# VectorE share of the depthwise convolution reworked into two alternating tap chains with a deferred per-tile merge

A Trainium2 kernel in raw Bass, reviewed for correctness before it was run.

## The reference

~~~python
import jax, jax.numpy as jnp
from jax import lax
import numpy as np
import math
D_MODEL = 1024
BATCH = 1
SEQ = 512
DEPTH = 2
N_A = DEPTH // 2
N_B = DEPTH - N_A
HEAD_DIM = 64
MEM_LEN = 256
N_MEM_HEADS = 4
MEM_WIDTH = N_MEM_HEADS * HEAD_DIM
MIX_WIDTH = D_MODEL - MEM_WIDTH
CONV_CH = MIX_WIDTH
CONV_WIDTH = 31
N_FOX_HEADS = MIX_WIDTH // HEAD_DIM
D_FF = 2816
FFN_CONV_WIDTH = 3
BLOCK_Q = 128
RMS_EPS = 1e-6
LN_EPS = 1e-5
def rmsnorm(x, g):
    xf = x.astype(jnp.float32)
    y = xf * lax.rsqrt(jnp.mean(xf * xf, axis=-1, keepdims=True) + RMS_EPS)
    return (y * g.astype(jnp.float32)).astype(x.dtype)
def layernorm(x, g, b):
    xf = x.astype(jnp.float32)
    mu = jnp.mean(xf, axis=-1, keepdims=True)
    var = jnp.mean(jnp.square(xf - mu), axis=-1, keepdims=True)
    y = (xf - mu) * lax.rsqrt(var + LN_EPS)
    return (y * g.astype(jnp.float32) + b.astype(jnp.float32)).astype(x.dtype)
def causal_dwconv(x, w, b):
    width, ch = w.shape
    y = lax.conv_general_dilated(
        x, w[:, None, :].astype(x.dtype), window_strides=(1,),
        padding=((width - 1, 0),), dimension_numbers=("NWC", "WIO", "NWC"),
        feature_group_count=ch)
    return y + b
def conformer_conv(u, b_glu, w_dw, b_dw, ln_g, ln_b):
    u = u + b_glu
    a, gate = jnp.split(u, 2, axis=-1)
    v = a * jax.nn.sigmoid(gate)
    v = causal_dwconv(v, w_dw, b_dw)
    v = layernorm(v, ln_g, ln_b)
    return jax.nn.silu(v)
def memory_attention(q, mem_k, mem_v):
    b, s, _ = q.shape
    qh = q.reshape(b, s, N_MEM_HEADS, HEAD_DIM)
    kh = mem_k.reshape(b, -1, N_MEM_HEADS, HEAD_DIM)
    vh = mem_v.reshape(b, -1, N_MEM_HEADS, HEAD_DIM)
    logits = jnp.einsum("bshd,bmhd->bhsm", qh, kh).astype(jnp.float32) * (HEAD_DIM ** -0.5)
    p = jax.nn.softmax(logits, axis=-1).astype(vh.dtype)
    o = jnp.einsum("bhsm,bmhd->bshd", p, vh)
    return o.reshape(b, s, MEM_WIDTH)
def forgetting_attention(q, k, v, cum_logf):
    b, s, h, dh = q.shape
    scale = dh ** -0.5
    outs = []
    for i in range(s // BLOCK_Q):
        q0 = i * BLOCK_Q
        kend = q0 + BLOCK_Q
        qb = q[:, q0:kend]
        kb = k[:, :kend]
        vb = v[:, :kend]
        logits = jnp.einsum("bqhd,bkhd->bhqk", qb, kb).astype(jnp.float32) * scale
        logits = logits + cum_logf[:, :, q0:kend, None] - cum_logf[:, :, None, :kend]
        qpos = q0 + jnp.arange(BLOCK_Q)
        kpos = jnp.arange(kend)
        logits = jnp.where(kpos[None, :] <= qpos[:, None], logits, -jnp.inf)
        p = jax.nn.softmax(logits, axis=-1).astype(vb.dtype)
        outs.append(jnp.einsum("bhqk,bkhd->bqhd", p, vb))
    return jnp.concatenate(outs, axis=1)
def conv_ffn(h, w_up, w_dw, b_dw, w_down):
    u = h @ w_up
    u = causal_dwconv(u, w_dw, b_dw)
    gate, val = jnp.split(u, 2, axis=-1)
    return (jax.nn.silu(gate) * val) @ w_down
def first_inputs(seed: int = 0) -> dict:
    key = jax.random.key(seed)
    ks = jax.random.split(key, 24)
    f32 = jnp.float32
    nrm = lambda k, shape, scale: jax.random.normal(k, shape, f32) * scale
    gain = lambda k, shape: 1.0 + 0.05 * jax.random.normal(k, shape, f32)
    d = D_MODEL
    return {
        "x": jax.random.normal(ks[0], (BATCH, SEQ, d), f32),
        "mem": jax.random.normal(ks[1], (BATCH, MEM_LEN, d), f32),
        "g_mix": gain(ks[2], (DEPTH, d)),
        "w_in_a": nrm(ks[3], (N_A, d, 2 * CONV_CH + MEM_WIDTH), d ** -0.5),
        "b_glu": nrm(ks[4], (N_A, 2 * CONV_CH), 0.02),
        "w_dw_a": nrm(ks[5], (N_A, CONV_WIDTH, CONV_CH), CONV_WIDTH ** -0.5),
        "b_dw_a": nrm(ks[6], (N_A, CONV_CH), 0.02),
        "ln_g": gain(ks[7], (N_A, CONV_CH)),
        "ln_b": nrm(ks[8], (N_A, CONV_CH), 0.02),
        "g_kv": gain(ks[9], (d,)),
        "w_kvf": nrm(ks[10], (d, 2 * MIX_WIDTH + N_FOX_HEADS), d ** -0.5),
        "b_f": 2.0 + 0.5 * jax.random.normal(ks[11], (N_FOX_HEADS,), f32),
        "w_in_b": nrm(ks[12], (N_B, d, MIX_WIDTH + MEM_WIDTH), d ** -0.5),
        "g_mem": gain(ks[13], (d,)),
        "w_mem_kv": nrm(ks[14], (DEPTH, d, 2 * MEM_WIDTH), d ** -0.5),
        "w_out": nrm(ks[15], (DEPTH, d, d), d ** -0.5),
        "g_ffn": gain(ks[16], (DEPTH, d)),
        "w_up": nrm(ks[17], (DEPTH, d, 2 * D_FF), d ** -0.5),
        "w_dw_f": nrm(ks[18], (DEPTH, FFN_CONV_WIDTH, 2 * D_FF), FFN_CONV_WIDTH ** -0.5),
        "b_dw_f": nrm(ks[19], (DEPTH, 2 * D_FF), 0.02),
        "w_down": nrm(ks[20], (DEPTH, D_FF, d), D_FF ** -0.5),
        "g_final": gain(ks[21], (d,)),
    }
def first_block(x, mem, g_mix, w_in_a, b_glu, w_dw_a, b_dw_a, ln_g, ln_b, g_kv, w_kvf, b_f,
              w_in_b, g_mem, w_mem_kv, w_out, g_ffn, w_up, w_dw_f, b_dw_f, w_down, g_final):
    bsz, seq, _ = x.shape
    mem_n = rmsnorm(mem, g_mem)
    k_sh = v_sh = cum_logf = None
    for l in range(DEPTH):
        h = rmsnorm(x, g_mix[l])
        mem_k, mem_v = jnp.split(mem_n @ w_mem_kv[l], 2, axis=-1)
        if l < N_A:
            p = h @ w_in_a[l]
            u, q_mem = p[..., :2 * CONV_CH], p[..., 2 * CONV_CH:]
            mix = conformer_conv(u, b_glu[l], w_dw_a[l], b_dw_a[l], ln_g[l], ln_b[l])
        else:
            if l == N_A:
                hk = rmsnorm(x, g_kv)
                kvf = hk @ w_kvf
                k_sh = kvf[..., :MIX_WIDTH].reshape(bsz, seq, N_FOX_HEADS, HEAD_DIM)
                v_sh = kvf[..., MIX_WIDTH:2 * MIX_WIDTH].reshape(bsz, seq, N_FOX_HEADS, HEAD_DIM)
                f_logit = (kvf[..., 2 * MIX_WIDTH:] + b_f).astype(jnp.float32)
                cum_logf = jnp.cumsum(jax.nn.log_sigmoid(f_logit), axis=1).transpose(0, 2, 1)
            p = h @ w_in_b[l - N_A]
            q, q_mem = p[..., :MIX_WIDTH], p[..., MIX_WIDTH:]
            q = q.reshape(bsz, seq, N_FOX_HEADS, HEAD_DIM)
            mix = forgetting_attention(q, k_sh, v_sh, cum_logf).reshape(bsz, seq, MIX_WIDTH)
        mem_o = memory_attention(q_mem, mem_k, mem_v)
        x = x + jnp.concatenate([mix, mem_o], axis=-1) @ w_out[l]
        x = x + conv_ffn(rmsnorm(x, g_ffn[l]), w_up[l], w_dw_f[l], b_dw_f[l], w_down[l])
    return rmsnorm(x, g_final)
GRID_W = 64
CHUNK = 128
Q_BLOCK = 128
D_A = D_MODEL // 2
H_A = 8
HD_A = D_A // H_A
D_B = D_MODEL // 2
H_B = D_B // HEAD_DIM
KV_HEADS = 2
Q_PER_KV = H_B // KV_HEADS
D_KV = KV_HEADS * HEAD_DIM
ROPE_AXIS_DIM = HEAD_DIM // 2
ROPE_THETA = 10000.0
EPS = 1e-6
SPLITS = (D_A, D_A, D_A, D_B, D_KV, D_KV, D_B)
D_IN = sum(SPLITS)
D_MIX = D_A + D_B
def rmsnorm_2(x, g):
    xf = x.astype(jnp.float32)
    y = xf * lax.rsqrt(jnp.mean(xf * xf, axis=-1, keepdims=True) + EPS)
    return (y * g.astype(jnp.float32)).astype(x.dtype)
def layernorm_2(x, g, b):
    xf = x.astype(jnp.float32)
    mu = jnp.mean(xf, axis=-1, keepdims=True)
    var = jnp.mean(jnp.square(xf - mu), axis=-1, keepdims=True)
    y = (xf - mu) * lax.rsqrt(var + EPS)
    return (y * g.astype(jnp.float32) + b.astype(jnp.float32)).astype(x.dtype)
def axial_rope_tables(seq_len):
    rows = seq_len // GRID_W
    row = jnp.broadcast_to(jnp.arange(rows, dtype=jnp.float32)[:, None], (rows, GRID_W)).reshape(-1)
    col = jnp.broadcast_to(jnp.arange(GRID_W, dtype=jnp.float32)[None, :], (rows, GRID_W)).reshape(-1)
    inv = ROPE_THETA ** (-jnp.arange(0, ROPE_AXIS_DIM, 2, dtype=jnp.float32) / ROPE_AXIS_DIM)
    ang_r = row[:, None] * inv[None, :]
    ang_c = col[:, None] * inv[None, :]
    return jnp.cos(ang_r), jnp.sin(ang_r), jnp.cos(ang_c), jnp.sin(ang_c)
def _rot_half(x, cos, sin):
    n = x.shape[-1] // 2
    c = cos[:, None, :].astype(x.dtype)
    s = sin[:, None, :].astype(x.dtype)
    x1, x2 = x[..., :n], x[..., n:]
    return jnp.concatenate([x1 * c - x2 * s, x2 * c + x1 * s], axis=-1)
def apply_axial_rope(x, tables):
    cr, sr, cc, sc = tables
    xr = _rot_half(x[..., :ROPE_AXIS_DIM], cr, sr)
    xc = _rot_half(x[..., ROPE_AXIS_DIM:], cc, sc)
    return jnp.concatenate([xr, xc], axis=-1)
def gmlp_group(u, v, ln_g, ln_b, ws, sb):
    b, s, _ = v.shape
    nc = s // CHUNK
    vn = layernorm_2(v, ln_g, ln_b).reshape(b, nc, CHUNK, H_A, HD_A)
    z = jnp.einsum('hij,bcjhd->bcihd', ws, vn) + sb.T[None, None, :, :, None]
    return u * z.reshape(b, s, D_A)
def gqa_axial_attention(q, k, v, qn_g, kn_g, tables):
    b, s, _ = q.shape
    q = rmsnorm_2(q.reshape(b, s, H_B, HEAD_DIM), qn_g)
    k = rmsnorm_2(k.reshape(b, s, KV_HEADS, HEAD_DIM), kn_g)
    v = v.reshape(b, s, KV_HEADS, HEAD_DIM)
    q = apply_axial_rope(q, tables)
    k = apply_axial_rope(k, tables)
    scale = HEAD_DIM ** -0.5
    nb = s // Q_BLOCK
    qb = q.reshape(b, nb, Q_BLOCK, KV_HEADS, Q_PER_KV, HEAD_DIM).transpose(1, 0, 2, 3, 4, 5)
    def attend(qblk):
        sc = jnp.einsum('bqkgd,bskd->bkgqs', qblk, k).astype(jnp.float32) * scale
        p = jax.nn.softmax(sc, axis=-1).astype(v.dtype)
        return jnp.einsum('bkgqs,bskd->bqkgd', p, v)
    o = lax.map(attend, qb)
    return o.transpose(1, 0, 2, 3, 4, 5).reshape(b, s, D_B)
def second_inputs(seed: int = 0) -> dict:
    key = jax.random.key(seed)
    ks = jax.random.split(key, 12)
    f32 = jnp.float32
    x = jax.random.normal(ks[0], (BATCH, SEQ, D_MODEL), f32)
    w_in = jax.random.normal(ks[1], (DEPTH, D_MODEL, D_IN), f32) * D_MODEL ** -0.5
    w_out = jax.random.normal(ks[2], (DEPTH, D_MIX, D_MODEL), f32) * D_MIX ** -0.5
    pre_g = 1.0 + 0.05 * jax.random.normal(ks[3], (DEPTH, D_MODEL), f32)
    post_g = 1.0 + 0.05 * jax.random.normal(ks[4], (DEPTH, D_MODEL), f32)
    ln_a_g = 1.0 + 0.05 * jax.random.normal(ks[5], (DEPTH, D_A), f32)
    ln_a_b = 0.02 * jax.random.normal(ks[6], (DEPTH, D_A), f32)
    spatial_w = jax.random.normal(ks[7], (DEPTH, H_A, CHUNK, CHUNK), f32) * CHUNK ** -0.5
    spatial_b = 1.0 + 0.05 * jax.random.normal(ks[8], (DEPTH, H_A, CHUNK), f32)
    q_norm_g = 1.0 + 0.05 * jax.random.normal(ks[9], (DEPTH, HEAD_DIM), f32)
    k_norm_g = 1.0 + 0.05 * jax.random.normal(ks[10], (DEPTH, HEAD_DIM), f32)
    return {"x": x, "w_in": w_in, "w_out": w_out, "pre_g": pre_g, "post_g": post_g,
            "ln_a_g": ln_a_g, "ln_a_b": ln_a_b, "spatial_w": spatial_w, "spatial_b": spatial_b,
            "q_norm_g": q_norm_g, "k_norm_g": k_norm_g}
def second_block(x, w_in, w_out, pre_g, post_g, ln_a_g, ln_a_b, spatial_w, spatial_b, q_norm_g, k_norm_g):
    seq_len = x.shape[1]
    tables = axial_rope_tables(seq_len)
    idx = list(np.cumsum(SPLITS)[:-1])
    for l in range(DEPTH):
        h = rmsnorm_2(x, pre_g[l])
        proj = jnp.einsum('bsd,de->bse', h, w_in[l])
        u_a, v_a, g_a, q, k, v, g_b = jnp.split(proj, idx, axis=-1)
        y_a = gmlp_group(u_a, v_a, ln_a_g[l], ln_a_b[l], spatial_w[l], spatial_b[l]) * jax.nn.silu(g_a)
        y_b = gqa_axial_attention(q, k, v, q_norm_g[l], k_norm_g[l], tables) * jax.nn.silu(g_b)
        y = jnp.concatenate([y_a, y_b], axis=-1)
        out = jnp.einsum('bse,ed->bsd', y, w_out[l])
        x = x + rmsnorm_2(out, post_g[l])
    return x
def setup_inputs(seed=0):
    out = dict(first_inputs(seed))
    for name, value in second_inputs(seed + 1).items():
        if name != "x":
            out[name + "_2"] = value
    return out
def reference(
    x, mem, g_mix, w_in_a, b_glu, w_dw_a, b_dw_a, ln_g, ln_b, g_kv, w_kvf, b_f, w_in_b, g_mem,
    w_mem_kv, w_out, g_ffn, w_up, w_dw_f, b_dw_f, w_down, g_final, w_in_2, w_out_2, pre_g_2,
    post_g_2, ln_a_g_2, ln_a_b_2, spatial_w_2, spatial_b_2, q_norm_g_2, k_norm_g_2,
):
    x = first_block(
        x, mem, g_mix, w_in_a, b_glu, w_dw_a, b_dw_a, ln_g, ln_b, g_kv, w_kvf, b_f, w_in_b,
        g_mem, w_mem_kv, w_out, g_ffn, w_up, w_dw_f, b_dw_f, w_down, g_final,
    )
    return second_block(
        x, w_in_2, w_out_2, pre_g_2, post_g_2, ln_a_g_2, ln_a_b_2, spatial_w_2, spatial_b_2,
        q_norm_g_2, k_norm_g_2,
    )
_drawn_inputs = setup_inputs
def setup_inputs(seed=0):
    import zlib
    import numpy as np
    out = dict(_drawn_inputs(seed))
    spreads = {}
    factors = {'ln_b': 2.724, 'g_mem': 6.029, 'ln_a_b_2': 3.948, 'q_norm_g_2': 8.0, 'k_norm_g_2': 8.0}
    for name, (base, spread) in spreads.items():
        noise = np.random.default_rng([zlib.crc32(name.encode()), seed]).standard_normal(out[name].shape)
        drawn = base * np.exp(spread * noise) if base else spread * noise
        out[name] = __import__('jax').numpy.asarray(drawn.astype(out[name].dtype))
    for name, factor in factors.items():
        out[name] = (out[name] * factor).astype(out[name].dtype)
    return out
~~~

## The kernel before

This version passed the check below.

Parts that the change does not touch are left out, as marked.

~~~python
from contextlib import ExitStack
import concourse.bass as bass
from concourse import mybir
P = 128
T = 512
TM = 256
D = 1024
KT = D // P
HD = 64
MIX = 768
MT = MIX // P
CW = 31
PE_TAPS = 8
DVE_TAPS = CW - PE_TAPS
ROOT_BITS = float(0x5F3759DF)
DFF = 2816
FT = DFF // P
QT = T // P
UNIT = KT * P
SLOTS = 4
AHEAD = SLOTS - 1
N_FOX = 12
N_MEM = 4
N_GQA = 8
DA = 512
AT = DA // P
RMS_EPS = 1e-6
LN_EPS = 1e-5
EPS_2 = 1e-6
NEG = -1e30
UP_UNITS = 2 * FT
DOWN_PER_TILE = 3
DOWN_UNITS = DOWN_PER_TILE * KT
U_GLU = 0
U_QM0 = U_GLU + 2 * MT
U_MEM = U_QM0 + 2
# ... lines 37 to 39 left out
U_KVF = U_DN0 + DOWN_UNITS
U_Q = U_KVF + 2 * MT + 1
# ... lines 42 to 47 left out
UNITS = U_IN2 + 2 * L2_UNITS
# ... lines 49 to 54 left out
PARAMS = {}
def _place_params():
    at = 0
    for name, n in (("g_mix0", KT), ("g_mix1", KT), ("b_glu", 2 * MT), ("w_dw_a", MT * CW), ("b_dw_a", MT),
                    ("ln_g", MT), ("ln_b", MT), ("g_kv", KT), ("b_f", 1), ("g_mem", KT), ("g_ffn0", KT),
                    ("g_ffn1", KT), ("w_dw_f0", 2 * FT * 3), ("w_dw_f1", 2 * FT * 3), ("b_dw_f0", 2 * FT),
# ... lines 61 to 66 left out
N_PARAMS = _place_params()
class Tally:
    def __init__(self, sem, engine):
        self.sem, self.engine, self.n, self.at = sem, engine, 0, 0
    def did(self, ins):
        self.n += 1
        ins.then_inc(self.sem, 1)
        return ins
    def wait(self):
        self.engine.wait_ge(self.sem, self.at + self.n)
    def link(self, ins):
        self.did(ins)
        self.wait()
def two_blocks(nc, wstream, xT, memT, params, consts, rope, wsT, sbT, out):
    f32, f32r, bf16 = mybir.dt.float32, mybir.dt.float32r, mybir.dt.bfloat16
    i32 = mybir.dt.int32
    ALU = mybir.AluOpType
    ACT = mybir.ActivationFunctionType
    AX = mybir.AxisListType
    MUL, ADD, SUB = ALU.mult, ALU.add, ALU.subtract
    ctx = ExitStack()
    with ctx:
# ... lines 89 to 120 left out
        small_t = put("small_t", [P, 64], f32)
        nmax = put("nmax", [P, 4], f32)
        rsum = put("rsum", [P, 4], f32)
        rinv = put("rinv", [P, 4], f32)
        cst = put("cst", [P, 4 * P + 2], f32)
        par = put("par", [P, N_PARAMS], f32)
        ident_b = put("ident_b", [P, P], bf16)
        mask_b = put("mask_b", [P, P], bf16)
        h0 = cursor[0]
        def region():
            at = [h0]
            def take(name, shape, dt=f32):
                n = 4
                for m in shape[1:]:
                    n *= m
                t = put(name, shape, dt, at[0])
                at[0] += (n + 31) // 32 * 32
                assert at[0] <= h0 + 2 * FT * T * 4
                return t
            return take
        assert h0 + 2 * FT * T * 4 <= nc.sbuf_usable_end, (h0 + 2 * FT * T * 4, nc.sbuf_usable_end)
        ident, ones, rotm = cst[:, 0:P], cst[:, P:2 * P], cst[:, 2 * P:3 * P]
        mask = cst[:, 3 * P:4 * P]
        headsel = cst[:, 4 * P:4 * P + 2]
        def col(name, k=0):
            return par[:, PARAMS[name] + k:PARAMS[name] + k + 1]
        take = region()
        hid_hi = take("hid_hi", [P, FT, T], f32r)
        hid_lo = take("hid_lo", [P, FT, T], f32r)
        take = region()
        memx = take("memx", [P, KT, TM])
        mem_hi = take("mem_hi", [P, KT, TM], f32r)
        mem_lo = take("mem_lo", [P, KT, TM], f32r)
        glu = take("glu", [P, MT, T + CW - 1])
        conv = take("conv", [P, MT, T])
        qm0 = take("qm0", [P, 2, T])
        mem_kv0 = take("mem_kv0", [P, 4, TM])
        vm0 = take("vm0", [P, 2, TM])
        pt0 = [take(f"pt0_{i}", [P, 2, T]) for i in range(2)]
        sqm = [take(f"sqm{i}", [P, TM]) for i in range(2)]
        sqm_sum = take("sqm_sum", [P, TM])
        rstd_m = take("rstd_m", [P, TM])
        gate = [take(f"gate{i}", [P, T]) for i in range(2)]
        x_norm = [take(f"x_norm{i}", [P, T]) for i in range(2)]
        diag = take("diag", [P, PE_TAPS, P])
        conv_b = take("conv_b", [P, T])
        take = region()
        qf = take("qf", [P, MT, T])
        kf = take("kf", [P, MT, T])
        vst = [take(f"vst{i}", [P, T]) for i in range(2)]
        vf = take("vf", [P, QT, MIX])
        qm1 = take("qm1", [P, 2, T])
        vm1 = take("vm1", [P, 2, TM])
        pt1 = [take(f"pt1_{i}", [P, QT, T]) for i in range(2)]
        fl = [take(f"fl{i}", [P, T]) for i in range(4)]
        take = region()
        qk = take("qk", [P, 5, T])
        vch = take("vch", [P, T])
        vtok = take("vtok", [P, QT, P])
        va = take("va", [P, AT, T])
        ua = take("ua", [P, AT, T])
        ga = [take(f"ga{i}", [P, T]) for i in range(2)]
        gb = take("gb", [P, AT, T])
        va_tok = take("va_tok", [P, QT, DA])
        sq_qk = take("sq_qk", [P, 5, T])
        ws_sb = take("ws_sb", [P, N_GQA, P])
        sb_sb = take("sb_sb", [P, AT, P])
        rope_sb = take("rope_sb", [P, 2, T])
        roped = take("roped", [P, T])
        pt2 = [take(f"pt2_{i}", [P, QT, T]) for i in range(2)]
        def o_sb(m):
            return pt2[m // QT][:, m % QT, :]
        bank = [ctx.enter_context(nc.psum_tensor(f"bank{i}", [P, T], f32)) for i in range(8)]
        acc = bank[0:2]
        b_stat, b_cast = bank[2], bank[3]
        b_s = [bank[0], bank[1], bank[4], bank[5]]
        b_t = bank[6:8]
        b_o = bank[2:4]
        b_vt = [bank[6], bank[7]]
        def sem(name):
            return ctx.enter_context(nc.semaphore(name))
        consts_in = sem("consts_in")
        params_in = sem("params_in")
        x_in = [sem("x_in0"), sem("x_in1")]
        mem_in = sem("mem_in")
        l2_in = sem("l2_in")
        unit_in = [sem(f"unit_in{s}") for s in range(SLOTS)]
        unit_hi = sem("unit_hi")
        unit_lo = sem("unit_lo")
        unit_used = sem("unit_used")
        acc_free = sem("acc_free")
        consts_b = sem("consts_b")
        split_hi = sem("split_hi")
# ... lines 214 to 221 left out
        sum_up = sem("sum_up")
        dve_did = sem("dve_did")
        act_did = sem("act_did")
        memsplit_hi = sem("memsplit_hi")
        memsplit_lo = sem("memsplit_lo")
        x_normed = sem("x_normed")
        mem_normed = sem("mem_normed")
        glu_ok = sem("glu_ok")
        diag_ok = sem("diag_ok")
        conv_up = sem("conv_up")
        conv_down = sem("conv_down")
        s_sum = sem("s_sum")
        s_norm = sem("s_norm")
# ... lines 235 to 307 left out
        NORMS = [("x", KT, D, RMS_EPS), ("mem", KT, D, RMS_EPS), ("ln", MT, MIX, LN_EPS), ("f0", KT, D, RMS_EPS),
# ... lines 309 to 316 left out
        STATS = ["x", "mem", "ln", "f0", "b", "f1", "fin", "pre0", "qk0", "ln0", "post0", "pre1", "qk1", "ln1", "post1"]
# ... lines 318 to 382 left out
        def _(act):
            A = nc.scalar.activation
            own = Tally(act_did, act)
            def high(u, g=0):
                s = u % SLOTS
# ... lines 388 to 395 left out
            def split(no, gain, source, ready=None):
                for k in range(KT):
                    if ready is not None:
                        ready(k)
                    kw = {} if gain is None else {"scale": col(gain, k)}
                    A(xs_hi[:, k, :], source(k), ACT.Copy, **kw).then_inc(split_hi, 1)
            def square(name, k, source):
# ... lines 403 to 406 left out
            def residual(first, name):
                for m in range(KT):
                    high_for(first + m)
                    act.wait_ge(acc_free, accs_before(first + m) + 1)
                    square(name, m, x[:, m, :])
            def attend(a, hook):
                pairs = a.heads // 2
                for i in range(a.n + 6):
                    if i < a.n:
# ... lines 416 to 420 left out
                        A(prob[b % 3][:, 0:nk], b_s[b % 4][:, 0:nk], ACT.Exp, bias=nmax[:, b % 4:b % 4 + 1],
                          accum_out=rsum[:, b % 4:b % 4 + 1]).then_inc(at_exp, 1)
                    if i >= 13 and (i - 13) % 8 == 0 and (i - 13) // 8 < pairs:
                        hook((i - 13) // 8)
            def out_high(a):
# ... lines 426 to 432 left out
            def ffn(l, up, dn, name):
# ... lines 434 to 436 left out
                with act.Fori(0, FT // 2) as g:
                    for j in range(2):
# ... lines 439 to 443 left out
                        for e, (src, dst) in enumerate(((u_g, t_g), (u_v, t_v))):
                            act.wait_ge(acc_free, g * 4 + (acc0 + 2 * j + e + 1))
                            if e == 0:
                                act.wait_ge(h_lo, n + (l + 1))
# ... lines 448 to 454 left out
                for m in range(KT):
                    for c in range(DOWN_PER_TILE):
                        high_for(dn + m * DOWN_PER_TILE + c)
                    act.wait_ge(acc_free, accs_before(dn) + m + 1)
                    square(name, m, x[:, m, :])
            act.wait_ge(params_in, 16)
# ... lines 461 to 472 left out
            def conv_share(t):
                act.wait_ge(conv_up, t + 1)
                A(conv[:, t, :], b_s[2 + t % 2][:], ACT.Identity, bias=col("b_dw_a", t)).then_inc(conv_down, 1)
            for t in range(MT):
                high_for(2 * t)
                act.wait_ge(unit_used, 2 * t + 1)
                A(glu[:, t, CW - 1:], acc[0][:], ACT.Identity, bias=col("b_glu", t)).then_inc(acc_free, 1)
                if t:
                    conv_share(t - 1)
# ... lines 482 to 486 left out
                if t >= 2:
                    act.wait_ge(glu_ok, t - 1)
                A(gate[t % 2][:], acc[1][:], ACT.Sigmoid, bias=col("b_glu", MT + t)).then_inc(acc_free, 1)
                if t == 3:
                    act.wait_ge(mem_in, 16)
# ... lines 492 to 498 left out
            for j in range(2):
                high_for(U_QM0 + j)
                act.wait_ge(unit_used, U_QM0 + j + 1)
                A(qm0[:, j, :], acc[j % 2][:], ACT.Copy, scale=HD ** -0.5).then_inc(acc_free, 1)
                if j == 0:
                    conv_share(MT - 1)
            for j in range(8):
                high_for(U_MEM + j)
                act.wait_ge(unit_used, U_MEM + j + 1)
                dst = mem_kv0 if j < 4 else mem_kv1
                A(dst[:, j % 4, :], acc[j % 2][:, 0:TM], ACT.Copy).then_inc(acc_free, 1)
                if j == 4:
                    for t in range(MT):
                        act.wait_ge(s_cent, t + 1)
                        square("ln", t, conv[:, t, :])
            for t in range(2):
                values_down(VT_M0 + t, vm0[:, :, t * P:(t + 1) * P],
                            b_vt[t][:, 0:TM].rearrange("p (k c) -> p k c", c=P))
            for t in range(MT):
                act.wait_ge(s_norm, t + 1)
                own.link(A(conv[:, t, :], conv[:, t, :], ACT.Silu, scale=col("ln_g", t), bias=col("ln_b", t)))
                A(xs_hi[:, t, :], conv[:, t, :], ACT.Copy).then_inc(split_hi, 1)
            attend(att_m0, out_high(att_m0))
            residual(U_OUT0, "f0")
# ... lines 523 to 533 left out
            F = slice(0, N_FOX)
            act.wait_ge(acc_free, accs_before(U_Q))
            A(fl[1][F, :], fl[0][F, :], ACT.Abs, bias=par[F, PARAMS["b_f"]:PARAMS["b_f"] + 1]).then_inc(f_act, 1)
            act.wait_ge(f_act, 1)
# ... lines 538 to 550 left out
            for l in range(2):
                u0 = U_IN2 + l * L2_UNITS
                a0 = accs_before(u0)
                for k in range(KT):
                    act.wait_ge(x_new, KT * (X_FIN if l == 0 else X_C0) + k + 1)
                    if k == 0:
                        act.dma_start(ws_sb[:], wsT[:, l]).then_inc(l2_in, 16)
                        act.dma_start(sb_sb[:], sbT[:, l]).then_inc(l2_in, 16)
                        if l == 0:
                            act.dma_start(rope_sb[:], rope).then_inc(l2_in, 16)
                    A(xs_hi[:, k, :], x[:, k, :], ACT.Copy, scale=col(f"pre_g{l}", k)).then_inc(split_hi, 1)
                    square(f"pre{l}", k, x[:, k, :])
                for j in range(IN2_UNITS):
                    high_for(u0 + j)
                    act.wait_ge(acc_free, a0 + j + 1)
                    if j < 5:
                        A(sq_qk[:, j, :], qk[:, j, :], ACT.Square).then_inc(q_sq, 1)
                        A(qk[:, j, :], qk[:, j, :], ACT.Copy,
                          scale=col(f"qn{l}" if j < 4 else f"kn{l}")).then_inc(q_gain, 1)
                    if j == 9:
                        values_down(VT_C0 + l, vtok[:].rearrange("p q c -> p (q c)"), b_vt[0][:])
# ... lines 572 to 575 left out
                    if j == 15:
                        for t in range(AT):
                            act.wait_ge(s_norm, MT + AT * l + t + 1)
                            A(va[:, t, :], va[:, t, :], ACT.Identity, scale=col(f"lna_g{l}", t),
                              bias=col(f"lna_b{l}", t)).then_inc(s_act, 1)
                    if j in (17, 18):
                        for c in (2 * (j - 17), 2 * (j - 17) + 1):
# ... lines 583 to 597 left out
                for m in range(KT):
                    high_for(u0 + IN2_UNITS + m)
                    act.wait_ge(acc_free, a0 + IN2_UNITS + m + 1)
                    square(f"post{l}", m, o_sb(m))
        @block.vector
        def _(dve):
            V = nc.vector
            own = Tally(dve_did, dve)
            def take_acc(u, a):
                dve.wait_ge(unit_used, u + 1)
                return acc[a % 2]
            def scaled(dst, u, width=T, by=None, factor=None):
# ... lines 610 to 612 left out
                if factor is None:
                    V.tensor_tensor(dst, src[0:p, 0:width], by[0:p, 0:width], MUL).then_inc(acc_free, 1)
                else:
                    V.scalar_tensor_tensor(out=dst, in0=src[0:p, 0:width], scalar=factor, in1=by[0:p, 0:width],
                                           op0=MUL, op1=MUL).then_inc(acc_free, 1)
            def split(no, gain, source, ready=None):
                for k in range(KT):
                    dve.wait_ge(split_hi, KT * no + k + 1)
                    kw = 1.0 if gain is None else col(gain, k)
                    V.scalar_tensor_tensor(out=xs_lo[:, k, :], in0=source(k), scalar=kw,
                                           in1=xs_hi[:, k, :].bitcast(f32), op0=MUL, op1=SUB).then_inc(split_lo, 1)
            def add_square(name, k, first_waits=True):
# ... lines 625 to 629 left out
                else:
                    dve.wait_ge(sq_added, base + k)
                    V.tensor_tensor(sq_sum[:], sq_sum[:], src, ADD).then_inc(sq_added, 1)
            def invert(name):
                n = stat_no[name]
# ... lines 635 to 644 left out
                m, r, t = small_m[:, 0:w], small[:, 0:w], small_t[:, 0:w]
                own.link(V.tensor_scalar(m, b_stat[:, 0:w], 1.0 / channels, eps, MUL, ADD))
                own.link(V.tensor_scalar(t.bitcast(i32), m.bitcast(i32), 1, None, ALU.arith_shift_right))
                own.link(V.tensor_scalar(r.bitcast(i32), t.bitcast(i32), -1.0, ROOT_BITS, MUL, ADD))
                for step in range(3):
                    own.link(V.scalar_tensor_tensor(out=t, in0=r, scalar=-0.5, in1=r, op0=MUL, op1=MUL))
                    own.link(V.tensor_tensor(t, t, m, MUL))
                    ins = V.scalar_tensor_tensor(out=r, in0=t, scalar=1.5, in1=r, op0=ADD, op1=MUL)
                    if step < 2:
                        own.link(ins)
                ins.then_inc(stat_inv, 1)
            def spread(name, dst, width=T):
# ... lines 657 to 659 left out
            def residual(first, name):
                for m in range(KT):
                    u = first + m
                    src = take_acc(u, accs_before(u))
                    V.tensor_tensor(x[:, m, :], x[:, m, :], src[:], ADD).then_inc(acc_free, 1)
                    add_square(name, m)
            def attend(a, hook):
                pairs = a.heads // 2
                for i in range(a.n + 6):
# ... lines 669 to 682 left out
                    if 2 <= i <= a.n + 1:
# ... lines 684 to 687 left out
                        dve.wait_ge(at_t, b + 1)
                        if qt == 0 and h >= 2:
                            dve.wait_ge(at_o, 2 * a.p0 + h - 1)
                        V.tensor_copy(a.pt[h % 2][:, 0:nt, qt * P:(qt + 1) * P],
                                      b_t[b % 2][:, 0:nt * P].rearrange("p (k q) -> p k q", q=P)).then_inc(at_pt, 1)
                    if i >= 13 and (i - 13) % 8 == 0 and (i - 13) // 8 < pairs:
                        hook((i - 13) // 8)
            def out_low(a, no):
# ... lines 696 to 701 left out
            def ffn(l, up, dn, name):
                acc0 = accs_before(up)
                pairs0 = l * FT
                w0 = PARAMS[f"w_dw_f{l}"]
                own.link(V.memset(u_g[:, 0:2], 0.0))
                V.memset(u_v[:, 0:2], 0.0).then_inc(h_lo, 1)
                dve.wait_ge(h_lo, pairs0 + l + 1)
                with dve.Fori(0, FT // 2) as g:
                    for j in range(2):
                        pair = g * 2 + j
                        n = g * 2 + (pairs0 + j)
                        for e, dst in enumerate((u_g, u_v)):
                            dve.wait_ge(unit_used, g * 4 + (up + 2 * j + e + 1))
                            V.tensor_tensor(dst[:, 2:T + 2], acc[(acc0 + e) % 2][:], rstd[:], MUL).then_inc(acc_free, 1)
                        for e, (src, dst) in enumerate(((u_g, t_g), (u_v, t_v))):
                            ch = pair + e * FT
                            dve.wait_ge(tap0, n * 2 + (e + 1))
                            V.scalar_tensor_tensor(out=dst[:], in0=src[:, 1:1 + T],
                                                   scalar=par[:, bass.ds(ch * 3 + (w0 + 1), 1)], in1=dst[:],
                                                   op0=MUL, op1=ADD).then_inc(tap_mid, 1)
                            dve.wait_ge(tap_mid, n * 2 + (e + 1))
                            V.scalar_tensor_tensor(out=dst[:], in0=src[:, 0:T],
                                                   scalar=par[:, bass.ds(ch * 3 + w0, 1)], in1=dst[:],
                                                   op0=MUL, op1=ADD).then_inc(taps, 1)
                        dve.wait_ge(taps, n * 2 + 2)
                        dve.wait_ge(silu_g, n + 1)
                        V.tensor_tensor(t_g[:], t_g[:], t_v[:], MUL).then_inc(h_mul, 1)
                        dve.wait_ge(h_hi, n + 1)
                        V.tensor_tensor(hid_lo[:, pair, :], t_g[:], hid_hi[:, pair, :].bitcast(f32),
                                        SUB).then_inc(h_lo, 1)
                for m in range(KT):
                    dve.wait_ge(unit_used, dn + (m + 1) * DOWN_PER_TILE)
                    V.tensor_tensor(x[:, m, :], x[:, m, :], acc[(accs_before(dn) + m) % 2][:],
                                    ADD).then_inc(acc_free, 1)
                    add_square(name, m)
            def layer_norm(name, base, src, n):
                dve.wait_ge(sum_up, base[0] + 1)
                for t in range(n):
                    V.scalar_tensor_tensor(out=src[:, t, :], in0=b_vt[1][:], scalar=-1.0 / (n * P), in1=src[:, t, :],
                                           op0=MUL, op1=ADD).then_inc(s_cent, 1)
            def partial_sum(src, n, last):
                own.link(V.tensor_tensor(chan_sum[:], src[:, 0, :], src[:, 1, :], ADD))
                for t in range(2, n):
                    if t < n - 1:
                        own.link(V.tensor_tensor(chan_sum[:], chan_sum[:], src[:, t, :], ADD))
                    else:
                        V.tensor_tensor(chan_sum[:], chan_sum[:], src[:, t, :], ADD).then_inc(s_sum, 1)
            dve.wait_ge(params_in, 16)
            dve.wait_ge(x_in[0], 16)
            dve.wait_ge(x_in[1], 16)
            for t in range(MT):
                own.did(V.memset(glu[:, t, 0:CW - 1], 0.0))
            for k in range(KT):
                add_square("x", k)
            invert("x")
            spread("x", rstd)
            for k in range(KT + 1):
                if k < KT:
                    if k >= 2:
                        dve.wait_ge(split_lo, k - 1)
                    V.scalar_tensor_tensor(out=x_norm[k % 2][:], in0=x[:, k, :], scalar=col("g_mix0", k), in1=rstd[:],
                                           op0=MUL, op1=MUL).then_inc(x_normed, 1)
                if k:
                    dve.wait_ge(split_hi, k)
                    V.tensor_tensor(xs_lo[:, k - 1, :], x_norm[(k - 1) % 2][:], xs_hi[:, k - 1, :].bitcast(f32),
                                    SUB).then_inc(split_lo, 1)
            def conv_tile(t):
                dve.wait_ge(acc_free, 2 * t + 2)
                V.tensor_tensor(glu[:, t, CW - 1:], glu[:, t, CW - 1:], gate[t % 2][:], MUL).then_inc(glu_ok, 1)
                dve.wait_ge(glu_ok, t + 1)
                own.link(V.tensor_scalar(conv_b[:], glu[:, t, 0:T], col("w_dw_a", t * CW), None, MUL))
                for tap in range(1, DVE_TAPS):
                    if tap == 3:
                        dve.wait_ge(conv_down, t + 1)
                    dst = conv[:, t, :] if tap % 2 and tap > 2 else conv_b[:]
                    if tap > 3:
                        dve.wait_ge(dve_did, own.n - 1)
                    elif tap != 3:
                        own.wait()
                    own.did(V.scalar_tensor_tensor(out=dst, in0=glu[:, t, tap:tap + T],
                                                   scalar=col("w_dw_a", t * CW + tap), in1=dst, op0=MUL, op1=ADD))
                own.wait()
                own.link(V.tensor_tensor(conv[:, t, :], conv[:, t, :], conv_b[:], ADD))
                if t == 0:
                    own.link(V.tensor_copy(chan_sum[:], conv[:, 0, :]))
                elif t < MT - 1:
                    own.link(V.tensor_tensor(chan_sum[:], chan_sum[:], conv[:, t, :], ADD))
                else:
                    V.tensor_tensor(chan_sum[:], chan_sum[:], conv[:, t, :], ADD).then_inc(s_sum, 1)
            def mem_low(k):
                dve.wait_ge(memsplit_hi, k + 1)
                V.tensor_tensor(mem_lo[:, k, :], memx[:, k, :], mem_hi[:, k, :].bitcast(f32),
                                SUB).then_inc(memsplit_lo, 1)
            for t in range(MT):
                conv_tile(t)
                if t == 2:
                    for k in range(KT):
                        base = norm_at["mem"][1]
                        dve.wait_ge(squared, base + k + 1)
                        if k == 0:
                            V.tensor_copy(sqm_sum[:], sqm[k % 2][:]).then_inc(sq_added, 1)
                        else:
                            dve.wait_ge(sq_added, base + k)
                            V.tensor_tensor(sqm_sum[:], sqm_sum[:], sqm[k % 2][:], ADD).then_inc(sq_added, 1)
                if t == 3:
                    invert("mem")
                if t == 4:
                    spread("mem", rstd_m, TM)
                    for k in range(KT):
                        V.scalar_tensor_tensor(out=memx[:, k, :], in0=memx[:, k, :], scalar=col("g_mem", k),
                                               in1=rstd_m[:], op0=MUL, op1=MUL).then_inc(mem_normed, 1)
                    for k in range(KT):
                        mem_low(k)
            layer_norm("ln", (0,), conv, MT)
            for t in range(MT):
                add_square("ln", t)
            invert("ln")
            spread("ln", rstd_ln)
            for t in range(MT):
                V.tensor_tensor(conv[:, t, :], conv[:, t, :], rstd_ln[:], MUL).then_inc(s_norm, 1)
            for t in range(MT):
                dve.wait_ge(split_hi, KT * SP_YA + t + 1)
                V.tensor_tensor(xs_lo[:, t, :], conv[:, t, :], xs_hi[:, t, :].bitcast(f32), SUB).then_inc(split_lo, 1)
            attend(att_m0, out_low(att_m0, SP_YA))
            residual(U_OUT0, "f0")
            split(SP_F0, "g_ffn0", lambda k: x[:, k, :])
            invert("f0")
            spread("f0", rstd)
            ffn(0, U_UP0, U_DN0, "b")
            split(SP_KV, "g_kv", lambda k: x[:, k, :])
            invert("b")
            spread("b", rstd)
            for t in range(MT):
                scaled(kf[:, t, :], U_KVF + t)
            for t in range(MT):
                if t >= 2:
                    dve.wait_ge(vt_up, VT_F + t - 1)
                scaled(vst[t % 2][:], U_KVF + MT + t)
            F = slice(0, N_FOX)
            scaled(fl[0][F, :], U_KVF + 2 * MT)
            dve.wait_ge(acc_free, accs_before(U_Q))
            own.link(V.tensor_scalar(fl[2][F, :], fl[0][F, :], par[F, PARAMS["b_f"]:PARAMS["b_f"] + 1], 0.0,
                                     ADD, ALU.min))
            split(SP_Q, "g_mix1", lambda k: x[:, k, :])
            dve.wait_ge(f_act, 3)
            own.link(V.tensor_tensor(fl[0][F, :], fl[1][F, :], fl[2][F, :], SUB))
            own.link(V.memset(fl[2][F, :], 1.0))
            V.tensor_tensor_scan(fl[3][F, :], fl[2][F, :], fl[0][F, :], 0.0, MUL, ADD).then_inc(f_done, 1)
            for t in range(MT):
                scaled(qf[:, t, :], U_Q + t, factor=HD ** -0.5)
            for t in range(2):
                scaled(qm1[:, t, :], U_Q + MT + t, factor=HD ** -0.5)
            attend(att_f, out_low(att_f, SP_YF))
            attend(att_m1, out_low(att_m1, SP_YF))
            residual(U_OUT1, "f1")
            split(SP_F1, "g_ffn1", lambda k: x[:, k, :])
            invert("f1")
            spread("f1", rstd)
            ffn(1, U_UP1, U_DN1, "fin")
            invert("fin")
            spread("fin", rstd)
            def enter(l, update):
                for k in range(KT + 1):
                    if k < KT:
                        update(k)
                    if k > 0 and l < 2:
                        j = k - 1
                        dve.wait_ge(split_hi, KT * (SP_C0, SP_C1)[l] + j + 1)
                        V.scalar_tensor_tensor(out=xs_lo[:, j, :], in0=x[:, j, :], scalar=col(f"pre_g{l}", j),
                                               in1=xs_hi[:, j, :].bitcast(f32), op0=MUL, op1=SUB).then_inc(split_lo, 1)
                        add_square(f"pre{l}", j)
            def final_norm(k):
                V.scalar_tensor_tensor(out=x[:, k, :], in0=x[:, k, :], scalar=col("g_final", k), in1=rstd[:],
                                       op0=MUL, op1=MUL).then_inc(x_new, 1)
            enter(0, final_norm)
            for l in range(2):
# ... lines 878 to 882 left out
                for j in range(IN2_UNITS):
# ... lines 884 to 886 left out
                    if 6 <= j < 11:
                        t = j - 6
                        dve.wait_ge(q_gain, 5 * l + t + 1)
                        dve.wait_ge(rot_up, 5 * l + t + 1)
                        own.link(V.tensor_tensor(roped[:], b_s[2 + t % 2][:], rope_sb[:, 1, :], MUL))
                        own.link(V.tensor_tensor(qk[:, t, :], qk[:, t, :], rope_sb[:, 0, :], MUL))
                        V.tensor_tensor(qk[:, t, :], qk[:, t, :], roped[:], ADD).then_inc(rope_ok, 1)
                        dve.wait_ge(rope_ok, 5 * l + t + 1)
                    if j == 7:
                        invert(f"qk{l}")
                    if j == 9:
                        dve.wait_ge(acc_free, a0 + 10)
                        partial_sum(va, AT, None)
                    if 9 <= j < 14:
# ... lines 901 to 915 left out
                    if 15 <= j < 19:
                        t = j - 15
                        dve.wait_ge(ga_silu, AT * l + t + 1)
                        own.link(V.tensor_tensor(ua[:, t, :], ua[:, t, :], ga[(14 + t) % 2][:], MUL))
                    if j >= 18:
                        t = j - 18
                        dve.wait_ge(z_up, AT * l + t + 1)
                        own.link(V.tensor_tensor(va[:, t, :].rearrange("p (c i) -> p c i", i=P),
                                                 b_s[2 + t % 2][:].rearrange("p (c i) -> p c i", i=P),
                                                 sb_sb[:, t:t + 1, :].to_broadcast([P, QT, P]), ADD))
                        V.tensor_tensor(ua[:, t, :], ua[:, t, :], va[:, t, :], MUL).then_inc(ya_ok, 1)
                no = (SP_YC0, SP_YC1)[l]
# ... lines 928 to 942 left out
                for m in range(KT):
                    u = u0 + IN2_UNITS + m
                    src = take_acc(u, accs_before(u))
                    V.tensor_copy(o_sb(m), src[:]).then_inc(acc_free, 1)
                    add_square(f"post{l}", m)
                invert(f"post{l}")
                spread(f"post{l}", rstd)
                def post(k):
                    own.link(V.scalar_tensor_tensor(out=o_sb(k), in0=o_sb(k), scalar=col(f"post_g{l}", k), in1=rstd[:],
                                                    op0=MUL, op1=MUL))
                    V.tensor_tensor(x[:, k, :], x[:, k, :], o_sb(k), ADD).then_inc(x_new, 1)
                enter(l + 1, post)
        @block.tensor
        def _(pe):
            MM = nc.tensor.matmul
# ... lines 958 to 961 left out
            def unit(u, a, hi=xs_hi, lo=xs_lo, width=T, first=None, hook=None, g=0, first_sem=None):
                slot = u % SLOTS
                pe.wait_ge(unit_lo, g * SLOTS + (u + 1))
                if a >= 2:
                    pe.wait_ge(acc_free, g * SLOTS + (a - 1))
                for k in range(KT):
                    if first is not None:
                        pe.wait_ge(split_lo if first_sem is None else first_sem, first + k + 1)
                    last = products(acc[a % 2][:, 0:width], slot, k, hi[:, k, :], lo[:, k, :], k == 0, k == KT - 1)
                    if k == 3 and hook is not None:
                        hook()
                last.then_inc(unit_used, 1)
# ... lines 974 to 999 left out
            def attend(a):
# ... lines 1001 to 1022 left out
                def output(h):
                    p = a.p0 + h // 2
                    pe.wait_ge(at_pt, a.i0 + QT * (h + 1))
                    if h % 2 == 0 and p >= 2:
                        pair = p - 2
                        b = [c for c in attentions if c.p0 <= pair][-1]
# ... lines 1029 to 1038 left out
                for i in range(a.n):
                    transposes(i)
                    if i + 3 < a.n:
                        scores(i + 3)
                    if i % QT == 1 and i > QT:
                        output(i // QT - 1)
                output(a.heads - 1)
            def ffn(l, up, dn, name, no):
# ... lines 1047 to 1059 left out
                with pe.Fori(0, 2) as g:
                    for m in range(4):
                        pe.wait_ge(acc_free, g * 4 + (a0 + m - 1))
                        for c in range(DOWN_PER_TILE):
                            u = dn + m * DOWN_PER_TILE + c
# ... lines 1065 to 1074 left out
            for j in range(2 * MT + 2):
                unit(j, j, first=KT * SP_A if j == 0 else None)
                if j >= 2 and j % 2 == 0:
                    t = j // 2 - 1
                    pe.wait_ge(glu_ok, t + 1)
                    pe.wait_ge(diag_ok, t + 1)
                    if t >= 2:
                        pe.wait_ge(conv_down, t - 1)
                    for tap in range(PE_TAPS):
                        last = MM(b_s[2 + t % 2][:], diag[:, tap, :],
# ... lines 1085 to 1090 left out
            for j in range(8):
# ... lines 1092 to 1096 left out
                if j == 5:
                    stat("ln")
            pe.wait_ge(acc_free, accs_before(U_OUT0))
            cast("ln")
            pe.wait_ge(s_cent, MT)
# ... lines 1102 to 1111 left out
            for j in range(2 * MT + 1):
                unit(U_KVF + j, accs_before(U_KVF + j), first=KT * SP_KV if j == 0 else None,
                     hook=(lambda: stat("b")) if j == 0 else (lambda: cast("b")) if j == 1 else None)
                if j > MT:
                    t = j - 1 - MT
                    pe.wait_ge(acc_free, accs_before(U_KVF + MT + t) + 1)
                    values_up(VT_F + t, vst[t % 2], QT)
            for j in range(KT):
                unit(U_Q + j, accs_before(U_Q + j), first=KT * SP_Q if j == 0 else None)
            pe.wait_ge(acc_free, accs_before(U_OUT1))
            pe.wait_ge(vt_down, VT_M1)
            for t in range(2):
# ... lines 1124 to 1136 left out
            for l in range(2):
                u0 = U_IN2 + l * L2_UNITS
                a0 = accs_before(u0)
                for j in range(IN2_UNITS):
# ... lines 1141 to 1158 left out
                    if j == 8:
                        pe.wait_ge(acc_free, a0 + 6)
                        values_up(VT_C0 + l, vch, QT)
                    if 9 <= j < 14:
# ... lines 1163 to 1189 left out
                    if j >= 18:
# ... lines 1191 to 1201 left out
                        last.then_inc(z_up, 1)
                pe.wait_ge(acc_free, a0 + IN2_UNITS)
                pe.wait_ge(cast_down, cast_no[f"ln{l}"] + 1)
                pe.wait_ge(ya_ok, AT * (l + 1))
# ... lines 1206 to 1245 left out
def _params(a):
# ... lines 1247 to 1255 left out
    for l in range(2):
# ... lines 1257 to 1264 left out
        put(f"qn{l}", np.tile(a["q_norm_g_2"][l], 2))
        put(f"kn{l}", np.tile(a["k_norm_g_2"][l], 2))
# ... lines 1267 to 1298 left out
def kernel(**inputs):
# ... lines 1300 to 1315 left out
    aps = {k: nc.dram_tensor(k, v.shape, mybir.dt.from_np(v.dtype), kind="ExternalInput").ap()
           for k, v in arrays.items()}
    out = nc.dram_tensor("out", (P, KT, T), mybir.dt.float32, kind="ExternalOutput").ap()
# ... lines 1319 to 1322 left out
~~~

## The change

VectorE's 23 taps are accumulated in two private buffers, even taps in `chain[0]` and odd taps in `chain[1]`, so that each tap depends only on the tap two before it. `conv[:, t, :]` no longer takes part in the tap loop. ScalarE's evacuation of the TensorE taps is therefore needed only at the end, when `conv_finish(t)` adds both chains to it. For tiles 0 to 4 that merge is postponed until after the next tile's GLU product, so TensorE can start that tile's taps sooner and VectorE waits less on `conv_down`.

~~~diff
--- before.py
+++ after.py
@@ -162,9 +162,9 @@
         rstd_m = take("rstd_m", [P, TM])
         gate = [take(f"gate{i}", [P, T]) for i in range(2)]
         x_norm = [take(f"x_norm{i}", [P, T]) for i in range(2)]
         diag = take("diag", [P, PE_TAPS, P])
-        conv_b = take("conv_b", [P, T])
+        chain = [take(f"chain{i}", [P, T]) for i in range(2)]
         take = region()
         qf = take("qf", [P, MT, T])
         kf = take("kf", [P, MT, T])
         vst = [take(f"vst{i}", [P, T]) for i in range(2)]
@@ -764,31 +764,33 @@
                 if k:
                     dve.wait_ge(split_hi, k)
                     V.tensor_tensor(xs_lo[:, k - 1, :], x_norm[(k - 1) % 2][:], xs_hi[:, k - 1, :].bitcast(f32),
                                     SUB).then_inc(split_lo, 1)
-            def conv_tile(t):
-                dve.wait_ge(acc_free, 2 * t + 2)
-                V.tensor_tensor(glu[:, t, CW - 1:], glu[:, t, CW - 1:], gate[t % 2][:], MUL).then_inc(glu_ok, 1)
-                dve.wait_ge(glu_ok, t + 1)
-                own.link(V.tensor_scalar(conv_b[:], glu[:, t, 0:T], col("w_dw_a", t * CW), None, MUL))
-                for tap in range(1, DVE_TAPS):
-                    if tap == 3:
-                        dve.wait_ge(conv_down, t + 1)
-                    dst = conv[:, t, :] if tap % 2 and tap > 2 else conv_b[:]
-                    if tap > 3:
-                        dve.wait_ge(dve_did, own.n - 1)
-                    elif tap != 3:
-                        own.wait()
-                    own.did(V.scalar_tensor_tensor(out=dst, in0=glu[:, t, tap:tap + T],
-                                                   scalar=col("w_dw_a", t * CW + tap), in1=dst, op0=MUL, op1=ADD))
-                own.wait()
-                own.link(V.tensor_tensor(conv[:, t, :], conv[:, t, :], conv_b[:], ADD))
+            def conv_finish(t):
+                dve.wait_ge(dve_did, own.n - 1)
+                dve.wait_ge(conv_down, t + 1)
+                own.link(V.tensor_tensor(conv[:, t, :], conv[:, t, :], chain[0][:], ADD))
+                own.link(V.tensor_tensor(conv[:, t, :], conv[:, t, :], chain[1][:], ADD))
                 if t == 0:
                     own.link(V.tensor_copy(chan_sum[:], conv[:, 0, :]))
                 elif t < MT - 1:
                     own.link(V.tensor_tensor(chan_sum[:], chan_sum[:], conv[:, t, :], ADD))
                 else:
                     V.tensor_tensor(chan_sum[:], chan_sum[:], conv[:, t, :], ADD).then_inc(s_sum, 1)
+            def conv_tile(t):
+                dve.wait_ge(acc_free, 2 * t + 2)
+                V.tensor_tensor(glu[:, t, CW - 1:], glu[:, t, CW - 1:], gate[t % 2][:], MUL).then_inc(glu_ok, 1)
+                if t:
+                    conv_finish(t - 1)
+                dve.wait_ge(glu_ok, t + 1)
+                for tap in range(DVE_TAPS):
+                    c = chain[tap % 2][:]
+                    window, weight = glu[:, t, tap:tap + T], col("w_dw_a", t * CW + tap)
+                    if tap < 2:
+                        own.did(V.tensor_scalar(c, window, weight, None, MUL))
+                    else:
+                        dve.wait_ge(dve_did, own.n - 1)
+                        own.did(V.scalar_tensor_tensor(out=c, in0=window, scalar=weight, in1=c, op0=MUL, op1=ADD))
             def mem_low(k):
                 dve.wait_ge(memsplit_hi, k + 1)
                 V.tensor_tensor(mem_lo[:, k, :], memx[:, k, :], mem_hi[:, k, :].bitcast(f32),
                                 SUB).then_inc(memsplit_lo, 1)
@@ -811,8 +813,9 @@
                         V.scalar_tensor_tensor(out=memx[:, k, :], in0=memx[:, k, :], scalar=col("g_mem", k),
                                                in1=rstd_m[:], op0=MUL, op1=MUL).then_inc(mem_normed, 1)
                     for k in range(KT):
                         mem_low(k)
+            conv_finish(MT - 1)
             layer_norm("ln", (0,), conv, MT)
             for t in range(MT):
                 add_square("ln", t)
             invert("ln")
~~~

## The check

The check is the build for the chip, then a run in the instruction-level simulator with its race detector on. The run must end, and the outputs must be finite and agree with the reference within bounds. The ways it can end:

A. it passes
B. a data race: two accesses to the same memory (SBUF, PSUM or DRAM) that nothing orders, a PSUM bank conflict among them
C. a semaphore race: a wait that different increments can meet, or an increment or clear that is not ordered with a wait and can change what the wait sees
D. deadlock or hang: instructions wait on each other for ever, whether the build finds the cycle, the simulator stops, or the run times out
E. NaN or inf turns up in an output or on the way
F. wrong values: finite, but they differ from the reference by more than the check allows
G. a read of memory that was never written or still holds another tile's data, or an access out of bounds
H. the build refuses the kernel: no space, an operand or instruction that the hardware rules do not allow, or a check of the builder such as low-precision accumulation
I. the chip stops the program with an error

## The review, before the run

**Space.** The region holds 86752 bytes per partition with the single `conv_b`. With two chains it holds 88800, under the asserted `2 * FT * T * 4` = 90112. The extra bytes overlap `hid_lo` and the last region's `pt2[1]`, which are written much later. Safe.

**Tap loop.** Taps 0 and 1 write fresh buffers. At tap k ≥ 2, `own.n` counts tap k-1 as its last entry, so `dve.wait_ge(dve_did, own.n - 1)` proves tap k-2 finished. Tap k-2 is the previous writer of `chain[k % 2]`. Safe.

**Window reads.** `dve.wait_ge(glu_ok, t + 1)` precedes the taps. The pad memsets are covered by the links in `invert("x")`. Safe.

**Chain reuse across tiles.** Both merge adds in `conv_finish(t - 1)` are `own.link`, so tap 0 of tile t cannot overwrite a chain still being read. Safe.

**`conv_down` and progress.**
- `conv_finish(t - 1)` needs `conv_down` ≥ t.
- ScalarE runs `conv_share(t - 1)` before tile t's sigmoid, and VectorE has already waited for that sigmoid with `acc_free, 2 * t + 2`.
- TensorE's taps for t-1 need `glu_ok` ≥ t, `diag_ok` and, from tile 2 on, `conv_down` ≥ t-2.
- The last `conv_share` runs in the `qm0` loop, which does not depend on `conv_finish(MT - 1)`.
- No cycle. Banks 4 and 5 keep their old handshake.

**Entry to `conv_finish`, the least trusted place.** It opens with `dve.wait_ge(dve_did, own.n - 1)`, which leaves the newest counted instruction unproven.
- `DVE_TAPS` = 31 - 8 = 23, so the last tap is 22. Since 22 % 2 = 0, it writes `chain[0]`. Tap 21 writes `chain[1]`.
- With N counted at that point, the wait at N-1 proves tap 21 and the finished `chain[1]`, but not tap 22.
- The first merge add is `V.tensor_tensor(conv[:, t, :], conv[:, t, :], chain[0][:], ADD)`. It reads exactly the buffer that tap 22 may still be writing.
- The relaxed wait would suit a merge that took `chain[1]` first. The removed code had a full `own.wait()` here.

**Does another edge cover it?**
- Tile 0: between tap 22 and the merge come an `acc_free` wait, the GLU product and `conv_down`. The first and last are raised by ScalarE work that depends on `glu_ok`, not on tap 22. The GLU product raises `glu_ok`, but that wait comes only after `conv_finish`. Uncovered.
- Tile 1: the same. Uncovered.
- Tile 2: the `sq_added` waits prove later VectorE work, so it may be covered by in-order completion.
- Tile 3: `invert("mem")` performs full links. Covered.
- Tile 4: `mem_low` waits on `memsplit_hi`, which follows `mem_normed`. Covered by in-order completion.
- Tile 5: `conv_finish(MT - 1)` directly follows tap 22, without even an intervening VectorE instruction. Uncovered.

Being on one engine does not save it. The Trainium skill's VectorE: DVE Perf Modes page says the drain between operations does not make a same-engine read after write safe, and reports stale tails. It does report that one intervening operation removed the effect on silicon, which could shelter tiles 0 and 1, but tile 5 has none. The rest of this kernel waits on a semaphore for each visible same-engine dependency on VectorE, including the distance-two ones in the tap loop.

**Rest of the merge.** The second add reads `chain[1]`, which is proven, and follows a link. The `chan_sum` updates are linked, and the last one raises `s_sum` for the statistics. `conv` is complete before `layer_norm` through `s_sum` and `sum_up`. Safe.

**Numerics.** Only the summation order changes, in fp32. All 23 taps enter once, and the bias still comes in through `conv_share`. No uninitialised read: both chains start with a `tensor_scalar`. If the simulator executes in order the values would be correct, so the unordered pair should surface in the race detector rather than as an output error.

Chances: A 7%, B 87%, C 1%, D 1%, E 0.5%, F 2%, G 0.5%, H 0.5%, I 0.5%.

Forecast: B

## The result

The version failed with a data race.

~~~text
RaceCondition: Single-core race (core 0)
READ(chain0_107) without proper synchronization with prior op WRITE(chain0_107) which is DVE instruction #67, but this READ is only synchronized with DVE instructions through #66.
Prior Instruction I-2670 : DVE TensorScalarPtr wait:S[dve_did]>=38 out=[dt.float32@chain0_107_set:[[512, 128], [1, 512]]] in=[dt.float32@glu_91_set+22:[[3252, 128], [1, 512]], dt.float32@par_83_set+50:[[677, 128], [1, 1]], dt.float32@chain0_107_set:[[512, 128], [1, 512]]] op0=AluOpType.mult reverse0=False op1=AluOpType.add reverse1=False apply_transpose=False is_tensor_scalar_addr=False is_scalar_tensor_tensor=True is_tensor_tensor_scan=False negate_second_output=False  update:S[dve_did]++1
Current Instruction I-2675 : DVE TensorTensor wait:S[conv_down]>=1 out=[dt.float32@conv_92_set:[[3072, 128], [1, 512]]] in=[dt.float32@conv_92_set:[[3072, 128], [1, 512]], dt.float32@chain0_107_set:[[512, 128], [1, 512]]] op=AluOpType.add  update:S[dve_did]++1
~~~

## The repair

A later version passed the same check. Against the failing version:

~~~diff
--- before.py
+++ after.py
@@ -760,19 +760,19 @@
                     if k >= 2:
                         dve.wait_ge(split_lo, k - 1)
                     V.scalar_tensor_tensor(out=x_norm[k % 2][:], in0=x[:, k, :], scalar=col("g_mix0", k), in1=rstd[:],
                                            op0=MUL, op1=MUL).then_inc(x_normed, 1)
                 if k:
                     dve.wait_ge(split_hi, k)
                     V.tensor_tensor(xs_lo[:, k - 1, :], x_norm[(k - 1) % 2][:], xs_hi[:, k - 1, :].bitcast(f32),
                                     SUB).then_inc(split_lo, 1)
             def conv_finish(t):
-                dve.wait_ge(dve_did, own.n - 1)
+                own.wait()
                 dve.wait_ge(conv_down, t + 1)
                 own.link(V.tensor_tensor(conv[:, t, :], conv[:, t, :], chain[0][:], ADD))
                 own.link(V.tensor_tensor(conv[:, t, :], conv[:, t, :], chain[1][:], ADD))
                 if t == 0:
                     own.link(V.tensor_copy(chan_sum[:], conv[:, 0, :]))
                 elif t < MT - 1:
                     own.link(V.tensor_tensor(chan_sum[:], chan_sum[:], conv[:, t, :], ADD))
                 else:
                     V.tensor_tensor(chan_sum[:], chan_sum[:], conv[:, t, :], ADD).then_inc(s_sum, 1)
~~~

## Why

**The lines.** `conv_finish` opens with `dve.wait_ge(dve_did, own.n - 1)`. Its first add then reads `chain[0]`:

`own.link(V.tensor_tensor(conv[:, t, :], conv[:, t, :], chain[0][:], ADD))`

`Tally.did` raises `n` at each counted instruction. A wait for `own.n - 1` therefore leaves exactly the newest counted instruction unproven.

In the tap loop that is sound. At tap k the newest counted instruction is tap k-1, which writes the other chain. The wait proves tap k-2, the previous writer of `chain[k % 2]`.

At the merge the parity differs. `DVE_TAPS` is 31 - 8 = 23, so the last tap is 22 and it writes `chain[0]`. The unproven instruction is the one whose result the first add reads.

**The arithmetic behind the message.**
- The prior instruction reads `glu_91_set+22` and `par_83_set+50`. In `par`, `w_dw_a` starts at 8 + 8 + 12 = 28, and 28 + 0 * 31 + 22 = 50. This is tap 22 of tile 0.
- Its wait is `S[dve_did]>=38`. From the lines shown, the count before it is 6 memsets, 11 links in `invert("x")` and taps 0 to 21, which makes 39. The wait is 39 - 1 = 38, as printed.
- Tap 22 raises the count to 40. `conv_finish(0)`, called inside `conv_tile(1)`, then waits only for 39, which tap 21 already supplies.
- The current instruction reads `conv` at offset 0 and waits `S[conv_down]>=1`. That is the first add of `conv_finish(0)`. The detector finds it synchronised through #66 while the writer is #67.

No other edge proves tap 22 here. The GLU product of tile 1 raises `glu_ok`, but VectorE waits for that only after `conv_finish(0)`. The `conv_down` increment comes from ScalarE, whose shown waits depend on TensorE's taps and so on `glu_ok`, not on tap 22.

**Other tiles.** By the same reading, tiles 1 and 5 have the same open pair. For tile 5, `conv_finish(MT - 1)` follows the last tap with no VectorE instruction between. For tiles 2, 3 and 4, the work placed after `conv_tile(t)` contains waits on later VectorE work that cover it, partly through lines that are left out. The run stopped at tile 0, so none of this was shown by it.

**The repair.** One line changes: `dve.wait_ge(dve_did, own.n - 1)` becomes `own.wait()`. For tile 0 the wait is now 40, the value that tap 22 itself brings. The line sits inside `conv_finish`, so all six tiles get it. It is a cure and not a silencing, because the add now starts only after completion of the instruction that writes its operand. The later version passed with this change alone.

The chain allocation, the relaxed wait inside the tap loop, the `conv_down` wait, the postponed call and the second add stay as they were. They have nothing to do with the fault.

Adding `chain[1]` first under the old wait should also be ordered, since tap 21 is proven and the link after that add would cover tap 22. This is not run.

**Not settled.** The evidence does not show whether the failing version's values would have been wrong in the simulator, or what the full wait costs in time.

## On a chip

It could do harm: the Trainium skill's VectorE: DVE Perf Modes page says the drain does not protect a same-engine read after write, and it measured stale tail columns on trn2 without a semaphore. The same page found that one intervening VectorE operation removed the effect, which may shelter tiles 0 and 1. By the code tile 5 has no such operation, but whether its `conv_down` wait gives enough delay, and how these fp32 operands behave, is not run.

## The review in hindsight

The review was right in letter and line. The deciding step was to ask which buffer the one unproven instruction writes, instead of accepting `own.n - 1` because the same expression is sound in the tap loop: "the last tap is 22. Since 22 % 2 = 0, it writes `chain[0]`."

It then compared that with the operand of the first add and looked, tile by tile, for another edge that might cover the pair. It found tile 0 uncovered, and tile 0 is where the detector stopped.

It also separated the GLU product's increment of `glu_ok` from the wait on it, which stands after `conv_finish`. Without that step the product could have been taken for a cover.

The forecast that in-order execution would leave the values correct, so that the race detector would object first, fits the message. The run does not test the values themselves. No real flaw shows in the argument.

## What to carry to other kernels

When a chain of operations is split into alternating accumulators with a wait that leaves the newest instruction out, work out which accumulator the last trip writes, from the actual trip count. At the point where the accumulators are merged, check for each instruction that some wait before it proves the last writer of every buffer it reads; the wait that fits the loop may not. Program order on one VectorE queue is no substitute: the detector rejects the pair, and the skill page on VectorE reports stale reads without a semaphore.
